# A change to a kernel

A Trainium2 kernel in Tile. Each change is traced through the code before it is run; then its result is given, and at the end why.

## The inputs

From the reference program:

~~~python
D_MODEL = 1024
BATCH = 1
SEQ = 256
DEPTH = 2
GRID_W = 64
CTX_LEN = 256
D_MIX = D_MODEL
NA_HEADS = 8
NA_HEAD_DIM = 64
NA_WIDTH = NA_HEADS * NA_HEAD_DIM
NA_KR = 8
NA_KC = 16
DN_HEAD_DIM = 128
DN_WIDTH = D_MIX - NA_WIDTH
DN_HEADS = DN_WIDTH // DN_HEAD_DIM
DN_CONV = 5
DN_CHUNK = 64
ROPE_THETA = 10000.0
D_FF_DENSE = 2816
N_EXPERTS = 8
TOP_K = 2
D_FF_EXPERT = 3584
N_DENSE = (DEPTH + 1) // 2
N_MOE = DEPTH // 2
DEEPNORM_ALPHA = (2.0 * DEPTH) ** 0.25
DEEPNORM_BETA = (8.0 * DEPTH) ** -0.25
P_IN = 3 * NA_WIDTH + 4 * DN_WIDTH + 4 * DN_HEADS
LN_EPS = 1e-5
RMS_EPS = 1e-6
kernel_name = 'hybrid_natten_gdn_moe_diffusion_block'
_drawn_inputs = setup_inputs
def setup_inputs(seed: int = 0) -> dict:
    key = jax.random.key(seed)
    ks = jax.random.split(key, 32)
    f32 = jnp.float32
    D = D_MODEL
    def nrm(k, shape, s):
        return jax.random.normal(k, shape, f32) * s
    dt = jnp.exp(jax.random.uniform(ks[9], (DEPTH, 2, DN_HEADS), f32, math.log(1e-3), math.log(1e-1)))
    return {
        'x': nrm(ks[0], (BATCH, SEQ, D), 1.0),
        'c': nrm(ks[1], (BATCH, D), 1.0),
        'ctx': nrm(ks[2], (BATCH, CTX_LEN, D), 1.0),
        'c_ctx': nrm(ks[3], (D,), 1.0),
        'w_mod': nrm(ks[4], (DEPTH, D, 6 * D), 0.5 * D ** -0.5),
        'b_mod': nrm(ks[5], (DEPTH, 6 * D), 0.02),
        'w_in': nrm(ks[6], (DEPTH, D, P_IN), D ** -0.5),
        'dn_conv_w': nrm(ks[7], (DEPTH, DN_CONV, 3 * DN_WIDTH), DN_CONV ** -0.5),
        'dn_a_log': jnp.log(jax.random.uniform(ks[8], (DEPTH, 2, DN_HEADS), f32, 1.0, 16.0)),
        'dn_dt_bias': dt + jnp.log(-jnp.expm1(-dt)),
        'dn_norm_g': 1.0 + nrm(ks[10], (DEPTH, DN_HEAD_DIM), 0.02),
        'na_rpb': nrm(ks[11], (DEPTH, NA_HEADS, 2 * NA_KR - 1, 2 * NA_KC - 1), 0.1),
        'na_out_g': 1.0 + nrm(ks[12], (DEPTH, NA_WIDTH), 0.02),
        'w_out': nrm(ks[13], (DEPTH, D_MIX, D), DEEPNORM_BETA * D_MIX ** -0.5),
        'ln1_g': 1.0 + nrm(ks[14], (DEPTH, D), 0.02),
        'ln1_b': nrm(ks[15], (DEPTH, D), 0.02),
        'ln2_g': 1.0 + nrm(ks[16], (DEPTH, D), 0.02),
        'ln2_b': nrm(ks[17], (DEPTH, D), 0.02),
        'ffn_w_gate': nrm(ks[18], (N_DENSE, D, D_FF_DENSE), D ** -0.5),
        'ffn_w_up': nrm(ks[19], (N_DENSE, D, D_FF_DENSE), D ** -0.5),
        'ffn_w_down': nrm(ks[20], (N_DENSE, D_FF_DENSE, D), DEEPNORM_BETA * D_FF_DENSE ** -0.5),
        'moe_router': nrm(ks[21], (N_MOE, D, N_EXPERTS), D ** -0.5),
        'moe_w_gate': nrm(ks[22], (N_MOE, N_EXPERTS, D, D_FF_EXPERT), D ** -0.5),
        'moe_w_up': nrm(ks[23], (N_MOE, N_EXPERTS, D, D_FF_EXPERT), D ** -0.5),
        'moe_w_down': nrm(ks[24], (N_MOE, N_EXPERTS, D_FF_EXPERT, D), DEEPNORM_BETA * D_FF_EXPERT ** -0.5),
    }
def setup_inputs(seed=0):
    import zlib
    import numpy as np
    out = dict(_drawn_inputs(seed))
    spreads = {}
    factors = {'b_mod': 3.564, 'dn_a_log': 4.161, 'dn_norm_g': 44.786, 'na_rpb': 8.0, 'na_out_g': 26.511}
    for name, (base, spread) in spreads.items():
        noise = np.random.default_rng([zlib.crc32(name.encode()), seed]).standard_normal(out[name].shape)
        drawn = base * np.exp(spread * noise) if base else spread * noise
        out[name] = __import__('jax').numpy.asarray(drawn.astype(out[name].dtype))
    for name, factor in factors.items():
        out[name] = (out[name] * factor).astype(out[name].dtype)
    return out
~~~

## The kernel

This version passes the check below. Parts that the changes do not touch are left out, as marked.

~~~python
import math
from contextlib import ExitStack
import numpy as np
import concourse.bass as bass
import concourse.tile as tile
from concourse import bacc, mybir
F32 = mybir.dt.float32
F32R = mybir.dt.float32r
I32 = mybir.dt.int32
AF = mybir.ActivationFunctionType
ALU = mybir.AluOpType
AX = mybir.AxisListType
PSUM = bass.MemoryType.PSUM
DRAM = bass.MemoryType.DRAM
P = 128
D = 1024
KD = D // P
FF = 2816
NFF = FF // P
FE = 3584
NE = 8
ALPHA = 4.0 ** 0.25
LN_EPS = 1e-5
RMS_EPS = 1e-6
NEG = -1e30
def run(*gens):
# ... lines 27 to 37 stand in the diff
        ]
    def pool(self, stack, name, bufs=1, side=None, space=None):
        kw = dict(name=name, bufs=bufs, reuse_waits="tile")
        if side:
            kw["side"] = side
        if space is not None:
            kw = dict(name=name, bufs=bufs, space=space)
        return stack.enter_context(self.tc.tile_pool(**kw))
    def mm(self, *a, **k):
        self.nc.tensor.matmul(*a, **k)
    def mm3(self, ps, ah, al, bh, bl, start, stop):
# ... lines 49 to 70 stand in the diff
    def s2(self, shape, dt=F32, name="s2"):
        return self.pt.tile(list(shape), dt, name=name, tag="t")
    def inp(self, shape, name):
        return self.big(shape, name=name)
# ... lines 75 to 78 left out
    def pst(self, tag, shape=(P, 512), name="ps"):
        if tag == "e":
            self.ne += 1
            tag = ("acc", "acc", "m")[self.ne % 3]
        kw = dict(bufs=dict(m=1, g=3).get(tag, 2))
        return self.ps.tile(list(shape), F32, name=name, tag=tag, **kw)
    def run(self):
        nc, tc, I = self.nc, self.tc, self.I
        with ExitStack() as top:
# ... lines 88 to 96 stand in the diff
            self.tri = (self.cst[:, 1], self.cst[:, 2])
# ... lines 98 to 106 stand in the diff
            self.mhalf = c.tile([P, 16], F32, name="mhalf")
            nc.vector.memset(self.mhalf, -0.5)
# ... lines 109 to 126 stand in the diff
                self.pd = self.pool(pre, "db", bufs=6)
                self.pa = self.pool(pre, "at", bufs=2)
# ... lines 129 to 142 stand in the diff
            self.moe(x1, ab)
    def mod_block(self, l, n):
# ... lines 145 to 156 stand in the diff
                )
        ev = self.s2([P, 512], name="mev")
        nc.scalar.copy(ev, acc)
        mt = self.pst("m", (P, 4, P), name="mt")
        for j in range(4):
            nc.tensor.transpose(mt[:, j], ev[:, j * P : (j + 1) * P], self.ident)
        sm = self.s2([P, 4, 2], name="msum")
        nc.vector.tensor_reduce(
            sm.unsqueeze(3), mt.rearrange("p j (g c) -> p j c g", g=4)[:, :, 0:2], AX.X, ALU.add
        )
        b = self.bm[:, l, 4 * n : 4 * n + 4].unsqueeze(2).broadcast_to([P, 4, 2])
        dst = self.mods[l][:, 4 * n : 4 * n + 4]
        if n // 2 in (1, 4):
            nc.vector.scalar_tensor_tensor(dst, sm, 1.0, b, ALU.add, ALU.add)
        else:
            nc.vector.tensor_tensor(dst, sm, b, ALU.add)
    def mod_next(self, n=1):
        for _ in range(n):
# ... lines 175 to 178 left out
    def xpose_mod(self, sc, sh, w, tiles, X):
        nc = self.nc
        s = slice(256 * w, 256 * w + 256)
        for k in range(KD):
            pt = self.pst("tp", (P, 256), name="xps")
            for i, t in enumerate(tiles):
                c = k % 4 * P
                nc.tensor.transpose(pt[:, i * P : (i + 1) * P], t[k // 4][:, c : c + P], self.ident)
            a, b = sc[:, k : k + 1], sh[:, k : k + 1]
            xf = self.s2([P, 256], name="xf")
            nc.vector.tensor_scalar(xf, pt, a, b, ALU.mult, ALU.add)
            hi, lo = X[k][0][:, s], X[k][1][:, s]
            nc.scalar.activation(hi, pt, AF.Identity, scale=a, bias=b)
            nc.vector.tensor_sub(lo, xf, hi.bitcast(F32))
            yield
    def mod_cols(self, l, ch, w):
        m = self.mods[l]
        return m[:, 8 * (ch + 1) : 8 * (ch + 2), w], m[:, 8 * ch : 8 * ch + 8, w]
# ... lines 197 to 203 left out
    def mixer(self, l, X, tail, keep=None):
        nc, tc, I = self.nc, self.tc, self.I
        last = l == 1
        NT = 2 if last else 4
        with ExitStack() as mx:
            C = self.pool(mx, f"c{l}")
# ... lines 210 to 238 left out
            def head(kind, h, hl, acc=None):
# ... lines 240 to 285 left out
                if kind == 1:
                    nc.any.tensor_copy(kT[h], tq)
                else:
                    qt = cv.rearrange("p s t -> p (s t)").rearrange("p (i c) -> p i c", i=4)
                    nc.any.tensor_copy(qt[:, 0:n], tq[:, 0:n])
# ... lines 291 to 297 stand in the diff
                        head(kind, 2 * pair + j, hl)
                        yield
            def decays(c0, c1, acc):
                for k in range(KD):
                    xh, xl = X[k]
# ... lines 303 to 357 left out
            NP = [four(4, f"NP{d}") for d in range(2)]
# ... lines 359 to 538 left out
            for n in plan["sub"]:
                next(t, None)
                fill(n)
            run(t)
# ... lines 543 to 553 stand in the diff
            per, credit = [plan["per"]], [0.0]
            def drive(*gens):
                gens = list(gens)
# ... lines 557 to 575 left out
            ms, xs = {w: [None] * KD for w in range(2)}, {}
            NA = lambda w: self.merge_na(w, na, gain, ms[w])
            DN = lambda w: self.merge_dn(w, odn, sz, sz_d, gain, ms[w])
            def W(w, tags=("acc", "g")):
                xs[w] = self.rows(self.x2_d if last else I["xtok"], (2 * w, 2 * w + 1))
                gr = self.row(l, 16, w, lambda hf: self.big(name="gr"))
                yield from self.merge_out(l, w, ms[w], xs[w], gr, tags)
# ... lines 583 to 589 stand in the diff
                out = self.merge_out_last(l, ms[0], xs, gr, x1)
                next(out)
                run(DN(0))
                run(out)
# ... lines 594 to 607 left out
        V[d, i] = [None, S0]
        end = sq == 0 and st == 1
# ... lines 610 to 628 left out
        V[d, i][0] = vn
# ... lines 630 to 729 left out
                st = self.st.tile([P, 4], F32, name="st", tag="st")
# ... lines 731 to 743 left out
                pt = self.pa.tile([P, 4, P], F32, name="pt", tag="a")
# ... lines 745 to 807 left out
        for hf in range(2):
# ... lines 809 to 816 left out
    def merge_out(self, l, w, ms, xs, gr, tags=("acc", "g")):
        st = [self.st.tile([P, 2, 6], F32, name="bst", tag="bst") for i in range(2)]
        tok = lambda i, k: [t[:, i * P : (i + 1) * P] for t in ms[k]]
        for hf in range(2):
# ... lines 821 to 837 left out
        st = [self.st.tile([P, 2, 6], F32, name="bst", tag="bst") for i in range(2)]
        tok = lambda i, k: [t[:, i * P : (i + 1) * P] for t in ms[k]]
        ws = [[], []]
# ... lines 841 to 849 left out
        for hf in range(2):
# ... lines 851 to 858 left out
    def residual(self, x, y, g, alpha, st=None):
# ... lines 860 to 865 left out
    def rows(self, src, tl, alloc=None):
        alloc = alloc or (lambda i, hf: self.big(name="xr"))
        xs = [[alloc(i, hf) for hf in range(2)] for i in tl]
        for i, x in zip(tl, xs):
            for hf in range(2):
                self.nc.sync.dma_start(x[hf], src[i][:, 512 * hf : 512 * hf + 512])
        return xs
# ... lines 873 to 887 left out
        gb = []
# ... lines 889 to 904 left out
        gb = self.ln_rows(l, which)
# ... lines 906 to 912 left out
    def ffn(self, X, tail):
        nc, I = self.nc, self.I
        m = self.mods[0]
        for half in range(2):
# ... lines 917 to 922 left out
                    H.append([tile(f"H{b}") for b in "hl"])
# ... lines 924 to 978 left out
        return X2, steps
    def moe(self, x1, ab):
        nc, tc, I = self.nc, self.tc, self.I
# ... lines 982 to 1010 stand in the diff
            lg = F.tile([P, 2, NE], F32, name="lg")
            for i in range(2):
                with tc.high_priority(offset=0 if i else tc.cur_priority - self.mark):
                    tok = slice(i * P, (i + 1) * P)
                    for hf in range(2):
                        pt = self.pst("tp", (P, 4, P), name="xps")
# ... lines 1017 to 1026 left out
                        self.mm(lpT[:, tok], rt[:, k], hT[:, k, tok], start=k == 0, stop=k == KD - 1)
                    v.tensor_copy(lgT[:, tok], lpT[:, tok])
                    nc.tensor.transpose(lp[:, i], lgT[:, tok], self.ident[0:NE, 0:NE])
                    for hf in range(2):
# ... lines 1031 to 1046 stand in the diff
            v.tensor_tensor(t4, lj, le, ALU.is_gt)
            v.tensor_add(t3, t3, t4)
            v.tensor_reduce(gate, t3, AX.X, ALU.add)
            v.tensor_scalar(sel, gate, 1.5, None, ALU.is_lt)
            pp = self.pst("e", (P, 3, NE), name="pp")
            self.mm(pp[:, 2], self.ones, sel[:, 0], start=True, stop=False)
            self.mm(pp[:, 2], self.ones, sel[:, 1], start=False, stop=True)
# ... lines 1054 to 1122 stand in the diff
            put_back(NE - 1)
            for i in range(2):
                bst = self.st.tile([P, 2, 6], F32, name="bst", tag="bst")
# ... lines 1126 to 1131 left out
                nc.gpsimd.tensor_tensor(mv[:, 1:2], mv[:, 1:2], self.mhalf[:, 0:1], ALU.pow)
                for hf, t in enumerate(ts):
                    v.scalar_tensor_tensor(t, t, mv[:, 0:1], gb[:, hf], ALU.subtract, ALU.mult)
# ... lines 1135 to 1144 stand in the diff
            return ((r[:, 1024 * j : 1024 * j + 1024], hl) for j, hl in enumerate(hls))
        hid = None
        for n in range(8):
# ... lines 1148 to 1154 stand in the diff
                if n == 0:
                    back()
# ... lines 1157 to 1207 stand in the diff
            first, last = k == 0, k == n - 1
            if rem == 32:
                g, first, last = g + 2 * (k % 2), k < 2, k >= n - 2
            self.mm(out[g * rem : (g + 1) * rem], x, w, start=first, stop=last, tile_position=(0, g * rem))
        def gateup(k0, parts):
            if k0 == 0:
                for w in range(0 if b0 else 2, 3 if rem else 2):
                    acc[w] = self.pst("e", name="ga")
# ... lines 1216 to 1222 stand in the diff
                    side(acc[2], w, k0 + q, KD, xr[:, k0 + q], r[:, 512 * q : 512 * q + 512])
# ... lines 1224 to 1238 stand in the diff
                if rem == 64:
                    nc.scalar.activation(sr[up], acc[2][0:64], AF.Silu)
                    nc.vector.tensor_tensor(sr[up], sr[up], acc[2][up], ALU.mult)
                else:
                    both = F2.tile([64, 512], F32, name="both", tag="sg")
# ... lines 1244 to 1252 left out
            return hh, hl, hr
        held = []
        def down(hid, k, part):
# ... lines 1256 to 1262 stand in the diff
                if rem == 64 or k % 2:
                    for kk, r in held:
                        for j in range(2):
# ... lines 1266 to 1334 stand in the diff
    cos, sin = np.zeros((256, 128), np.float32), np.zeros((256, 128), np.float32)
    for f, pos in enumerate((t // 64, t % 64)):
        ang = pos.astype(np.float32)[:, None] * inv
# ... lines 1338 to 1344 left out
def layout(i):
    ca = np.ascontiguousarray
    a = {}
    j = np.arange(P)
    tri = lambda m: m.astype(np.float32)
    lo = j[:, None] <= j[None, :]
    hi = j[:, None] >= j[None, :]
# ... lines 1352 to 1385 left out
    a["ln"] = ca(np.stack([i["ln1_g"], i["ln1_b"], i["ln2_g"], i["ln2_b"]]))
    gu = np.stack([i["ffn_w_gate"][0], i["ffn_w_up"][0]]).reshape(2, KD, P, NFF, P)
    a["w_gu"] = ca(gu.transpose(3, 2, 0, 1, 4)).reshape(NFF, P, 2048)
# ... lines 1389 to 1397 stand in the diff
    a["ad"] = ca(np.broadcast_to(ad[:, None], (2, P, 2, 8)))
    return a
def kernel(**inputs):
# ... lines 1401 to 1414 left out
~~~

## The check

Each version is built for the chip and then run in the instruction-level simulator with its race detector on. The run must end, and the outputs must be finite and agree with the reference within bounds. A version can fail by a data race, a semaphore race, a deadlock, NaN or inf, wrong values, a read of memory that it has not written, or a refusal by the build. The simulator fills memory that was never written with NaN and refuses most reads of bytes that still belong to an earlier tile. Tile gives a tile its slot at its first write; tiles of one tag take their slots in the order in which the code first writes them, while other ready work may be reordered; a deadlock over slots is found when the kernel is built.

## Change 1, to the kernel above

~~~diff
--- before.py
+++ after.py
@@ -27,11 +27,13 @@
     gens = list(gens)
     while gens:
         gens = [g for g in gens if next(g, gens) is None]
+TURNS = (0, 3, 1, 4, 2, 5, 6, 7)
+NS = 13
 class Kern:
     def __init__(self, tc, I, out):
         self.tc, self.nc, self.I, self.out = tc, tc.nc, I, out
         self.nload, self.nws, self.ne = 0, 0, 0
-        self.early, self.slots, self.wslots = [], [], []
+        self.early, self.slots, self.wslots, self.first = [], [], [], None
         self.plan = [
             dict(k=[0, 0, 1, 0], tri=[2, 0, 0, 0], sub=[2, 2, 1, 2, 1, 2, 3, 2], pre=0, per=1.25),
             dict(k=[0, 0, 1, 1], tri=[1, 0, 0, 0], sub=[1, 1, 1, 1, 0, 0, 0, 0], pre=0, per=1.3),
@@ -49,22 +51,22 @@
         self.mm(ps, ah, bl, start=start, stop=False)
         self.mm(ps, ah, bh, start=False, stop=False)
         self.mm(ps, al, bh, start=False, stop=stop)
-    def split(self, hi, lo, src, eng=None):
-        self.nc.scalar.copy(hi, src)
+    def split(self, hi, lo, src, eng=None, both=False):
+        eng.tensor_copy(hi, src) if both else self.nc.scalar.copy(hi, src)
         (eng or self.nc.vector).tensor_tensor(lo, src, hi.bitcast(F32), ALU.subtract)
     def load(self, src):
         if self.early:
             return self.early.pop(0)
         self.nload += 1
-        t = self.slots[self.nload % 6] if self.slots else self.raw.tile([P, 2048], F32, name="raw", tag="raw")
+        t = self.slots[self.nload % len(self.slots)] if self.slots else self.raw.tile([P, 2048], F32, name="raw", tag="raw")
         self.nc.sync.dma_start(t[:, 0 : src.shape[-1]], src)
         return t
-    def wsplit(self, r, w=2048, eng=(None, None)):
+    def wsplit(self, r, w=2048, eng=(None, None), both=False):
         for j in range((w + 1023) // 1024):
             n = min(1024, w - 1024 * j)
             self.nws += 1
             t = self.wslots[self.nws % 4] if self.wslots else self.wsp.tile([P, 2, 1024], F32R, name="ws", tag="ws")
-            self.split(t[:, 0, 0:n], t[:, 1, 0:n], r[:, j * 1024 : j * 1024 + n], eng[j])
+            self.split(t[:, 0, 0:n], t[:, 1, 0:n], r[:, j * 1024 : j * 1024 + n], eng[j], both)
             yield t[:, 0], t[:, 1]
     def big(self, shape=(P, 512), dt=F32, name="big"):
         return self.pb.tile(list(shape), dt, name=name, tag="b")
@@ -88,9 +90,15 @@
             self.const = c = self.pool(top, "const")
             self.dram = top.enter_context(tc.tile_pool(name="scr", bufs=1, space=DRAM))
             self.cst = c.tile([P, 5, P], F32, name="cst")
-            cT = c.tile([P, KD, 32], F32, name="cT")
+            self.st = self.pool(top, "st", bufs=4)
+            self.raw = self.pool(top, "raw", bufs=3)
+            self.wsp = self.pool(top, "wsp", bufs=2)
+            self.ps = self.pool(top, "ps", bufs=2, space=PSUM)
+            pre = top.enter_context(ExitStack())
+            early = self.pool(pre, "early")
+            cT = early.tile([P, KD, 32], F32, name="cT")
             nc.vector.memset(cT, 0.0)
-            craw = c.tile([P, KD, 2], F32, name="craw")
+            craw = early.tile([P, KD, 2], F32, name="craw")
             nc.scalar.dma_start(craw, I["c"])
             nc.scalar.dma_start(self.cst, I["cst"])
             self.ident = self.cst[:, 0]
@@ -98,9 +106,9 @@
             self.stri = (self.cst[:, 3], self.cst[:, 4])
             nc.scalar.activation(cT[:, :, 0:2], craw, AF.Silu)
             self.cT = cT
-            self.bm = c.tile([P, 2, 48], F32, name="bm")
+            self.bm = early.tile([P, 2, 48], F32, name="bm")
             nc.scalar.dma_start(self.bm, I["b_mod"])
-            self.rope = c.tile([P, 2, 2, 128], F32, name="rope")
+            self.rope = early.tile([P, 2, 2, 128], F32, name="rope")
             self.lnT = c.tile([P, 4, 2, KD], F32, name="lnT")
             nc.scalar.dma_start(self.lnT, I["lnT"])
             self.mods = [c.tile([P, 48, 2], F32, name=f"mod{l}") for l in range(2)]
@@ -109,18 +117,14 @@
             one = c.tile([P, 1], F32, name="one")
             nc.vector.memset(one, 1.0)
             self.ones = one.broadcast_to([P, P])
-            self.pads = [c.tile([P, 2, 260], F32, name=f"pad{i}") for i in range(2)]
+            self.pads = [early.tile([P, 2, 260], F32, name=f"pad{i}") for i in range(2)]
             for t in self.pads:
                 nc.vector.memset(t[:, :, 0:2], 0.0)
                 nc.vector.memset(t[:, :, 258:260], 0.0)
             self.x1_d = self.dram.tile([4, P, D], F32, name="x1d")
             self.x2_d = self.dram.tile([4, P, D], F32, name="x2d")
-            self.st = self.pool(top, "st", bufs=4)
-            self.raw = self.pool(top, "raw", bufs=3)
-            self.wsp = self.pool(top, "wsp", bufs=2)
-            self.ps = self.pool(top, "ps", bufs=2, space=PSUM)
             self.mod_queue = [(0, n) for n in range(4, 12)] + [(1, n) for n in range(12)]
-            with ExitStack() as pre:
+            with pre:
                 self.pb = self.pool(pre, "big", bufs=48)
                 self.pt = self.pool(pre, "tr", bufs=7)
                 self.pc = self.pool(pre, "ch", bufs=4)
@@ -129,14 +133,19 @@
                 self.pr = self.pool(pre, "ro", bufs=2)
                 X = self.xtiles()
                 xt = [[self.big(name="xt") for _ in range(2)] for i in range(4)]
-                for i in range(4):
-                    for hf in range(2):
-                        nc.scalar.dma_start(xt[i][hf], I["xtok"][i][:, 512 * hf : 512 * hf + 512])
                 nc.gpsimd.dma_start(self.rope, I["rope"])
-                for n in (0, 2, 1, 3):
-                    self.mod_block(0, n)
-                for w in range(2):
-                    run(self.xpose_mod(*self.mod_cols(0, 0, w), w, xt[2 * w : 2 * w + 2], X))
+                steps = [self.xpose_mod(*self.mod_cols(0, 0, w), w, xt[2 * w : 2 * w + 2], X) for w in range(2)]
+                for hf in range(2):
+                    for n in (hf, 2 + hf):
+                        self.mod_block(0, n)
+                    for j in ((0, 1), ())[hf]:
+                        for i in range(4):
+                            nc.sync.dma_start(xt[i][j], I["xtok"][i][:, 512 * j : 512 * j + 512])
+                        if j == 0:
+                            self.first = list(self.wsplit(self.load(I["w_in"][0, 2]), eng=[nc.gpsimd] * 2))
+                    for _ in range(4):
+                        for t in steps:
+                            next(t)
                 X2, tail = self.mixer(0, X, None)
                 X, tail = self.ffn(X2, tail)
                 x1, ab = self.mixer(1, X, tail, top)
@@ -145,12 +154,18 @@
         nc = self.nc
         acc = self.pst("m", name="mps")
         for half in range(2):
-            r = self.load(self.I["w_mod"][l, n, half])
+            src = self.I["w_mod"][l, n, half].rearrange("p (k c) -> p k c", k=4)
+            if l == 0 and n in (0, 2):
+                r = [self.big(name="mw") for kk in range(4)]
+                for kk, t in enumerate(r):
+                    nc.sync.dma_start(t, src[:, kk])
+            else:
+                r = self.load(self.I["w_mod"][l, n, half]).rearrange("p (k c) -> k p c", k=4)
             for kk in range(4):
                 self.mm(
                     acc[32 * kk : 32 * kk + 32],
                     self.cT[:, half * 4 + kk],
-                    r[:, kk * 512 : (kk + 1) * 512],
+                    r[kk],
                     start=half == 0,
                     stop=half == 1,
                     tile_position=(0, 32 * kk),
@@ -291,7 +306,9 @@
                     spill(q_d, h, n, qt)
             def heads(kind):
                 for pair in range(2):
-                    hls = self.wsplit(self.load(I["w_in"][l, 2 * kind + pair]), eng=[nc.gpsimd] * 2 if kind == 1 else lo)
+                    hls, self.first = self.first, None
+                    if hls is None:
+                        hls = self.wsplit(self.load(I["w_in"][l, 2 * kind + pair]), eng=[nc.gpsimd] * 2 if kind == 1 else lo)
                     if l == 0:
                         self.mod_next()
                     for j, hl in enumerate(hls):
@@ -543,11 +560,11 @@
             blocks_in()
             lo[1] = nc.gpsimd
             ux.close()
-            late = self.pool(mx, f"late{l}")
             if last:
                 x1 = self.pool(keep, "x1", side="right").tile([P, 2, D], F32, name="x1")
                 na = [self.big(name="na") for _ in range(NT)]
             else:
+                late = self.pool(mx, "late")
                 na = [late.tile([P, 512], F32, name=f"na{i}") for i in range(NT)]
             fill(plan["pre"])
             S, V = {}, {}
@@ -583,7 +600,7 @@
             while not done[0 if last else 1]:
                 fill(1)
             if last:
-                xs = self.rows(self.x2_d, range(2), lambda i, hf: late.tile([P, 512], F32, name=f"xr{i}{hf}"))
+                xs = self.rows(self.x2_d, range(2), lambda i, hf: x1[:, i, 512 * hf : 512 * hf + 512])
                 gr = self.row(l, 16, 0, lambda hf: self.big(name="gr"))
                 ab = self.mod_of_norm(1, 0, 1, 3, 0)
                 run(NA(0), F)
@@ -982,29 +999,29 @@
         v = nc.vector
         with ExitStack() as st:
             F = self.pool(st, "e")
-            ex = st.enter_context(ExitStack())
-            F2 = self.pool(ex, "e2", bufs=2)
-            self.raw2 = self.pool(ex, "raw2", bufs=3)
-            self.wsp2 = self.pool(ex, "wsp2", bufs=2)
+            F2 = self.pool(st, "e2", bufs=2)
+            raw2 = [self.pool(st, f"raw{j}") for j in range(3, NS)]
+            wsp2 = self.pool(st, "wsp2", bufs=2)
             rt = F.tile([P, KD, NE], F32, name="rt")
             nc.sync.dma_start(rt, I["router"])
-            before = F.tile([P, NE, NE], F32, name="before")
-            nc.sync.dma_start(before, I["before"])
-            iota = F.tile([P, 768], F32, name="iota")
+            cons = F.tile([P, NE + 3, NE], F32, name="cons")
+            nc.sync.dma_start(cons, I["cons"])
+            before = cons[:, 0:NE]
+            iota = F.tile([P, 640], F32, name="iota")
             nc.sync.dma_start(iota, I["iota"])
-            gb = F.tile([P, 4, 512], F32, name="gb", tag="x2")
-            for j in range(4):
-                row = I["ln"][j // 2, 1:2, 512 * (j % 2) : 512 * (j % 2) + 512]
-                nc.sync.dma_start(gb[:, j], row.broadcast_to([P, 512]))
-            self.slots = [p.tile([P, 2048], F32, name="raw", tag="raw") for p in [self.raw] * 3 + [self.raw2] * 3]
-            self.wslots = [p.tile([P, 2, 1024], F32R, name="ws", tag="ws") for p in [self.wsp] * 2 + [self.wsp2] * 2]
+            r = [p.tile([P, 2048], F32, name="raw", tag="raw") for p in [self.raw] * 3 + raw2]
+            self.slots = [r[3], r[-1], r[-2], r[1], r[2], r[0], *r[-3:3:-1]]
+            self.wslots = [p.tile([P, 2, 1024], F32R, name="ws", tag="ws") for p in [self.wsp] * 2 + [wsp2] * 2]
             self.nload, self.nws = 0, 0
-            early = [self.load(I["m_gu"][0, n, w, h]) for n, h, w in np.ndindex(2, 2, 2) if n + h < 2][:6]
-            hT = F.tile([P, KD, 256], F32, name="hT", tag="x0")
-            xe = [[F.tile([P, KD, 256], F32R, name=f"xe{j}{i}", tag=f"x{2 * i + j}") for j in range(2)] for i in range(2)]
-            th = F.tile([P, 2, D], F32R, name="th")
-            tl = F.tile([P, 2, D], F32R, name="tl")
-            gy = F.tile([P, 3, 512], F32, name="gy")
+            early = self.load_ahead(0)
+            gb = [[F2.tile([P, 512], F32, name="gb", tag=t) for hf in range(2)] for t in ("hh", "hl")]
+            for j, hf in np.ndindex(2, 2):
+                nc.sync.dma_start(gb[j][hf], I["ln"][j, 1:2, 512 * hf : 512 * hf + 512].broadcast_to([P, 512]))
+            hT = F.tile([P, KD, 256], F32, name="hT", tag="x")
+            xe = F.tile([P, 2, KD, P], F32R, name="xe", tag="x")
+            xe = [xe[:, j] for j in range(2)]
+            ht = F.tile([P, 2, D], F32, name="ht")
+            gy = F.tile([P, 2, 512], F32, name="gy")
             lpT = self.pst("e", (NE, 256), name="lpT")
             lgT = F.tile([NE, 256], F32, name="lgT")
             lp = self.pst("e", (P, 2, NE), name="lp")
@@ -1031,16 +1048,15 @@
                         pt = self.pst("tp", name="xps")
                         for c in range(4):
                             nc.tensor.transpose(pt[:, c * P : (c + 1) * P], hT[:, 4 * hf + c, tok], self.ident)
-                        s = slice(512 * hf, 512 * hf + 512)
-                        self.split(th[:, i, s], tl[:, i, s], pt)
-            split = [list(self.wsplit(r, eng=[nc.gpsimd] * 2)) for r in early[0:2]]
+                        dst = ht[:, i, 512 * hf : 512 * hf + 512]
+                        nc.scalar.copy(dst, pt) if hf else v.tensor_copy(dst, pt)
             v.tensor_copy(lg, lp)
             t3 = F2.tile([P, 2, NE, NE], F32, name="t3", tag="sg")
             t4 = F2.tile([P, 2, NE, NE], F32, name="t4", tag="sr")
             lj = lg.unsqueeze(2).broadcast_to([P, 2, NE, NE])
             le = lg.unsqueeze(3).broadcast_to([P, 2, NE, NE])
-            sel = F.tile([P, 2, NE], F32, name="sel")
-            gate = F.tile([P, 2, NE], F32, name="gate")
+            V = F.tile([P, 8, NE], F32, name="V")
+            pos, sel, gate = (V[:, 2 * j : 2 * j + 2] for j in (1, 2, 3))
             sm = F.tile([P, 2, 4], F32, name="sm")
             v.tensor_tensor(t3, lj, le, ALU.is_equal)
             v.tensor_tensor(t3, t3, before.unsqueeze(1).broadcast_to([P, 2, NE, NE]), ALU.mult)
@@ -1054,69 +1070,123 @@
             self.mm(pp[:, 0], self.stri[1], sel[:, 0], start=True, stop=True)
             self.mm(pp[:, 1], self.stri[1], sel[:, 1], start=True, stop=False)
             self.mm(pp[:, 1], self.ones, sel[:, 0], start=False, stop=True)
-            cnt = F.tile([P, NE], I32, name="cnt")
-            v.tensor_copy(cnt, pp[:, 2])
-            pos = F.tile([P, 2, 2, NE], F32, name="pos")
-            v.tensor_copy(pos[:, 0], pp[:, 0:2])
-            ns = [nc.values_load(cnt[0:1, e : e + 1], min_val=0, max_val=256) for e in range(NE)]
-            def pick(e):
-                oh = F2.tile([P, 2, 256], F32R, name="oh", tag="oh")
+            cnt = F.tile([P, 1], I32, name="cnt")
+            v.tensor_copy(cnt, pp[:, 2, 0:1])
+            v.tensor_copy(pos, pp[:, 0:2])
+            v.tensor_copy(V[:, 0], pp[:, 2])
+            ns = nc.values_load(cnt[0:1, 0:1], min_val=0, max_val=256)
+            self.which = [0] * NE
+            pos = [pos, None]
+            def pick(e, part=0):
+                oh = F2.tile([P, 2, P], F32, name="oh", tag="oh", bufs=1)
                 for i in range(2):
-                    pe, se = pos[:, 0, i, e : e + 1], sel[:, i, e : e + 1]
-                    v.tensor_scalar(oh[:, i], iota[:, 0:256], pe, se, ALU.is_equal, ALU.mult)
-                self.gather(xe[e % 2], th, tl, oh, 192)
+                    pe, se = pos[part][:, i, e : e + 1], sel[:, i, e : e + 1]
+                    v.tensor_scalar(oh[:, i], iota[:, 0:P], pe, se, ALU.is_equal, ALU.mult)
+                for q in range(4):
+                    gp = self.pst("e", (P, 2, P), name="gp")
+                    for c in range(2):
+                        k = 2 * q + c
+                        for i in range(2):
+                            self.mm(gp[:, c], ht[:, i, k * P : (k + 1) * P], oh[:, i], start=i == 0, stop=i == 1)
+                    self.split(*(t[:, 2 * q : 2 * q + 2] for t in xe), gp)
             Y = [self.pst("g", name=f"y{j}") for j in range(3)]
-            for y in Y:
-                v.tensor_scalar(y, tl[:, 1, 0:512].bitcast(F32), 0.0, None, ALU.mult)
-            ogT = [F.tile([P, 3, 256], F32, name=f"ogT{j}") for j in range(2)]
+            ogT = F.tile([P, 3, 256], F32R, name="ogT")
             def put_back(e):
-                ye = F2.tile([P, 3, 512], F32, name="yes", tag="ye", bufs=1)
-                for j in (2, 0, 1):
-                    v.tensor_tensor(ye[:, j], Y[j], gy[:, j], ALU.mult)
+                ye = {}
+                for j, tl, th in ((2, "sr", "og"), (0, "sg", "sr"), (1, "sg", "yh")):
+                    yl = F2.tile([P, 512], F32R, name="yl", tag=tl)
+                    yh = F2.tile([P, 512], F32R, name="yh", tag=th, bufs=2 if th == "sr" else 1)
+                    self.split(yh, yl, Y[j])
+                    ye[j] = yh, yl
                 for i in range(2):
                     tok = slice(i * P, i * P + P)
                     for hf in range(2):
                         sp = self.pst("tp", name="sp")
-                        self.mm(sp, ogT[e % 2][:, 1 + hf, tok], ye[:, 2], start=True, stop=False)
-                        self.mm(sp, ogT[e % 2][:, 0, tok], ye[:, hf], start=False, stop=True)
+                        for n, (o, y) in enumerate((o, y) for o, j in ((1 + hf, 2), (0, hf)) for y in ye[j]):
+                            self.mm(sp, ogT[:, o, tok], y, start=n == 0, stop=n == 3)
                         ya = x1[:, i, 512 * hf : 512 * hf + 512]
+                        v.scalar_tensor_tensor(sp, sp, gate[:, i, e : e + 1], gy[:, hf], ALU.mult, ALU.mult)
                         v.tensor_add(ya, ya, sp)
             pick(0)
+            for y in Y:
+                x = xe[1][:, 4:8].bitcast(F32)
+                v.tensor_scalar(y.rearrange("p (a b) -> p a b", a=4), x, 0.0, None, ALU.mult)
             self.row(1, 40, 0, lambda hf: gy[:, hf])
-            nc.gpsimd.memset(gy[:, 2], 0.0)
-            v.tensor_scalar(pos[:, 1], pos[:, 0], -float(P), None, ALU.add)
             v.tensor_reduce(sm[:, :, 0:1], lg, AX.X, ALU.max)
             v.tensor_tensor(gate, lg, sm[:, :, 0:1].broadcast_to([P, 2, NE]), ALU.subtract)
             nc.scalar.activation(gate, gate, AF.Exp)
+            for t in self.wslots:
+                nc.gpsimd.tensor_copy(t[:, 0, 0:1], gate[:, 1, 0:1])
+            split = [list(self.wsplit(r, eng=[None, nc.gpsimd])) for r in early[0:2]]
             v.tensor_tensor(gate, gate, sel, ALU.mult)
             v.tensor_reduce(sm[:, :, 1:2], gate, AX.X, ALU.add)
             v.reciprocal(sm[:, :, 2:3], sm[:, :, 1:2])
             v.tensor_tensor(gate, gate, sm[:, :, 2:3].broadcast_to([P, 2, NE]), ALU.mult)
-            for i in range(2):
-                x = x1[:, i].rearrange("p (j c) -> p j c", j=2)
-                nc.gpsimd.tensor_tensor(x, x, gb[:, 0:2], ALU.mult)
-                nc.gpsimd.tensor_tensor(x, x, gb[:, 2:4], ALU.add)
+            key = F.tile([P, NE], F32, name="key")
+            rank = F.tile([P, NE], F32, name="rank")
+            turn = F.tile([P, NE, NE], F32, name="turn")
+            t5 = F2.tile([P, NE, NE], F32, name="t5", tag="sr")
+            v.tensor_tensor(key, V[:, 0], cons[:, NE], ALU.add)
+            kj = key.unsqueeze(1).broadcast_to([P, NE, NE])
+            ke = key.unsqueeze(2).broadcast_to([P, NE, NE])
+            v.tensor_tensor(turn, kj, ke, ALU.is_equal)
+            v.tensor_tensor(turn, turn, before, ALU.mult)
+            v.tensor_tensor(t5, kj, ke, ALU.is_gt)
+            v.tensor_add(turn, turn, t5)
+            v.tensor_reduce(rank, turn, AX.X, ALU.add)
+            rj = rank.unsqueeze(1).broadcast_to([P, NE, NE])
+            v.tensor_tensor(turn, rj, cons[:, NE + 1].unsqueeze(2).broadcast_to([P, NE, NE]), ALU.is_equal)
+            v.tensor_copy(V[:, 1], cons[:, NE + 2])
+            t6 = F2.tile([P, 8, NE, NE], F32, name="t6", tag="sg")
+            ordered = F.tile([P, 8, NE], F32, name="ordered")
+            full = [P, 8, NE, NE]
+            v.tensor_tensor(t6, V.unsqueeze(2).broadcast_to(full), turn.unsqueeze(1).broadcast_to(full), ALU.mult)
+            v.tensor_reduce(ordered, t6, AX.X, ALU.add)
+            later = F.tile([P, 2, NE], F32, name="later")
+            v.tensor_scalar(later, ordered[:, 2:4], -float(P), None, ALU.add)
+            numbers = F.tile([P, 2, NE], I32, name="numbers")
+            v.tensor_copy(numbers, ordered[:, 0:2])
+            pos, sel, gate = [ordered[:, 2:4], later], ordered[:, 4:6], ordered[:, 6:8]
+            for i, hf in np.ndindex(2, 2):
+                x = x1[:, i, 512 * hf : 512 * hf + 512]
+                nc.gpsimd.tensor_tensor(x, x, gb[0][hf], ALU.mult)
+                nc.gpsimd.tensor_tensor(x, x, gb[1][hf], ALU.add)
             nc.gpsimd.tensor_scalar(x1, x1, ALPHA, None, ALU.mult)
-            nc.gpsimd.memset(xe[1][0][:, 0, 0:1].bitcast(F32), 0.0)
             for e in range(NE):
-                ahead = lambda: pick(e + 1) if e + 1 < NE else None
+                if e:
+                    ns = nc.values_load(numbers[0:1, 0, e : e + 1], min_val=0, max_val=256)
+                if e + 1 < NE:
+                    self.which[e + 1] = nc.values_load(
+                        numbers[0:1, 1, e + 1 : e + 2], engines=[mybir.EngineType.SP], min_val=0, max_val=NE - 1
+                    )
+                ear = ([self.slots[(42 * e + i + 1) % NS] for i in range(NS)], [] if e else split)
                 back = lambda: put_back(e - 1) if e else None
-                ear = ([], []) if e else (early, split)
-                few = lambda *a: self.expert_few(e, ear, *a, F2, xe[e % 2], Y, ogT[e % 2], ahead, back, gate, pos, iota, gy)
-                with tc.If(ns[e] <= 64) as cmp:
+                def ahead(w, e=e):
+                    if e + 1 < NE:
+                        self.load_ahead(e + 1) if w else pick(e + 1)
+                def again(w):
+                    if w:
+                        self.nload = 42 * e
+                        self.load_ahead(e)
+                    else:
+                        pick(e, 1)
+                def few(b0, rem, ear=ear, ahead=ahead, back=back, part=0):
+                    self.expert(e, ear, b0, rem, F2, xe, Y, ogT, ahead, back, sel, pos[part:], iota, ht)
+                with tc.If(ns <= 64) as cmp:
                     few(0, 64)
                 with cmp.Else():
-                    with tc.If(ns[e] <= P) as cmp:
+                    with tc.If(ns <= P) as cmp:
                         few(P, 0)
                     with cmp.Else():
-                        with tc.If(ns[e] <= P + 32) as cmp:
+                        with tc.If(ns <= P + 32) as cmp:
                             few(P, 32)
                         with cmp.Else():
-                            with tc.If(ns[e] <= P + 64) as cmp:
+                            with tc.If(ns <= P + 64) as cmp:
                                 few(P, 64)
                             with cmp.Else():
-                                self.expert_many(e, ear, F2, xe[e % 2], Y, ogT[e % 2], ahead, back, th, tl, gate, gy, x1)
-            gb = self.slots[0].rearrange("p (j c) -> p j c", j=4)
+                                few(P, 0, ahead=again)
+                                few(P, 0, (ear[0], []), back=lambda: put_back(e), part=1)
+            gb = self.slots[(self.nload + 1) % NS].rearrange("p (j c) -> p j c", j=4)
             for j in range(4):
                 row = I["ln"][2 + j // 2, 1:2, 512 * (j % 2) : 512 * (j % 2) + 512]
                 nc.sync.dma_start(gb[:, j], row.broadcast_to([P, 512]))
@@ -1135,10 +1205,19 @@
                 for hf, t in enumerate(ts):
                     v.scalar_tensor_tensor(t, t, mv[:, 1:2], gb[:, 2 + hf], ALU.mult, ALU.add)
                     nc.sync.dma_start(self.out[0, i * P : (i + 1) * P, 512 * hf : 512 * hf + 512], t)
+    def source(self, name, e, *at):
+        a = self.I[name]
+        if not e:
+            return a[(0, *at)]
+        return a[(bass.ds(self.which[e], 1), *at)].rearrange("o p c -> (o p) c")
+    def load_ahead(self, e):
+        gu = [self.source("m_gu", e, n, w, h) for n, h, w in np.ndindex(3, 2, 2)]
+        src = gu[:8] + [self.source("m_dn", e, j) for j in range(2)] + gu[8:]
+        return [self.load(a) for a in src[:NS]]
     def expert_chunks(self, e, early, gateup, act, down, spread, ahead, back, split=True):
         I = self.I
         self.early, done = list(early[0]), list(early[1])
-        self.nload, self.nws = len(early[0]), 0
+        self.nload, self.nws = 42 * e + len(early[0]), 0
         def parts(src):
             r = self.load(src)
             hls = iter(done.pop(0)) if done and split else self.wsplit(r) if split else iter([None, None])
@@ -1148,7 +1227,7 @@
             nxt = None
             if n < 7:
                 for half in range(2):
-                    gu = [parts(I["m_gu"][e, n, w, half]) for w in range(2)]
+                    gu = [parts(self.source("m_gu", e, n, w, half)) for w in range(2)]
                     for j in range(2):
                         gateup(4 * half + 2 * j, [next(g) for g in gu])
                 nxt = act()
@@ -1157,51 +1236,47 @@
                 if n == 3:
                     spread()
             else:
-                ahead()
+                ahead(0)
             if hid is not None:
                 for j2 in range(2):
-                    for j, part in enumerate(parts(I["m_dn"][e, 2 * (n - 1) + j2])):
+                    for j, part in enumerate(parts(self.source("m_dn", e, 2 * (n - 1) + j2))):
                         down(hid, 4 * (n - 1) + 2 * j2 + j, part)
             hid = nxt
-    def gather(self, xe, th, tl, oh, w):
-        for j, src in enumerate((th, tl)):
-            for q in range(4):
-                gp = self.pst("e", (P, 2, 256), name="gp")
-                for c in range(2):
-                    k = 2 * q + c
-                    for i in range(2):
-                        self.mm(gp[:, c], src[:, i, k * P : (k + 1) * P], oh[:, i], start=i == 0, stop=i == 1)
-                dst = xe[j][:, 2 * q : 2 * q + 2, 0:w]
-                if j == 0:
-                    self.nc.scalar.copy(dst, gp[:, :, 0:w])
-                else:
-                    self.nc.vector.tensor_copy(dst, gp[:, :, 0:w])
-    def expert_few(self, e, early, b0, rem, F2, xe, Y, ogT, ahead, back, gate, pos, iota, gy):
+        ahead(1)
+    def expert(self, e, early, b0, rem, F2, xe, Y, ogT, ahead, back, sel, pos, iota, ht):
         nc = self.nc
         nr = 3 if rem else 1
-        if not rem or not b0:
-            nc.gpsimd.memset(ogT[:, 1:3] if b0 else ogT[:, 0], 0.0)
         if rem:
             xr = F2.tile([P, KD, rem], F32, name="xr", tag="xr", bufs=1)
-            nc.vector.tensor_add(xr, xe[0].bitcast(F32)[:, :, b0 : b0 + rem], xe[1].bitcast(F32)[:, :, b0 : b0 + rem])
+            if b0:
+                oh = F2.tile([P, 2, P], F32, name="oh", tag="oh", bufs=1)
+                for i in range(2):
+                    pe, se = pos[1][:, i, e : e + 1], sel[:, i, e : e + 1]
+                    nc.vector.tensor_scalar(oh[:, i, 0:rem], iota[:, 0:rem], pe, se, ALU.is_equal, ALU.mult)
+                gp = self.pst("e", (P, KD, rem), name="gp")
+                for k in range(KD):
+                    for i in range(2):
+                        self.mm(gp[:, k], ht[:, i, k * P : (k + 1) * P], oh[:, i, 0:rem], start=i == 0, stop=i == 1)
+                nc.scalar.copy(xr, gp)
+            else:
+                nc.vector.tensor_add(xr, *(t.bitcast(F32)[:, :, 0:rem] for t in xe))
         def spread():
+            if not rem or not b0:
+                nc.gpsimd.memset((ogT[:, 1:3] if b0 else ogT[:, 0]).bitcast(F32), 0.0)
             og = F2.tile([P, 3, 2, P], F32, name="og", tag="og", bufs=1)
             for i in range(2):
-                pe, ge = pos[:, 0, i, e : e + 1], gate[:, i, e : e + 1]
+                pe, se = pos[0][:, i, e : e + 1], sel[:, i, e : e + 1]
                 if b0:
-                    nc.vector.tensor_scalar(og[:, 0, i], iota[:, 0:P], pe, ge, ALU.is_equal, ALU.mult)
+                    nc.vector.tensor_scalar(og[:, 0, i], iota[:, 0:P], pe, se, ALU.is_equal, ALU.mult)
                 for r in range(1, nr):
-                    c0 = P + P * r + 256 * (rem == 64)
-                    pr = pos[:, b0 // P, i, e : e + 1]
-                    nc.vector.tensor_scalar(og[:, r, i], iota[:, c0 : c0 + P], pr, ge, ALU.is_equal, ALU.mult)
+                    c0 = P * r + 256 * (rem == 64)
+                    pr = pos[b0 // P][:, i, e : e + 1]
+                    nc.vector.tensor_scalar(og[:, r, i], iota[:, c0 : c0 + P], pr, se, ALU.is_equal, ALU.mult)
             for r in range(0 if b0 else 1, nr):
                 ot = self.pst("tp", (P, 256), name="ot")
                 for i in range(2):
                     nc.tensor.transpose(ot[:, i * P : (i + 1) * P], og[:, r, i], self.ident)
                 nc.vector.tensor_copy(ogT[:, r], ot)
-            for g in range(P // rem if rem else 0):
-                s = slice(g * rem, (g + 1) * rem)
-                nc.any.tensor_copy(gy[s, 2], gy[s, g % 2])
         acc = {}
         y, yr = Y[0:2], Y[2]
         def side(out, g, k, n, x, w):
@@ -1216,7 +1291,7 @@
             for w, (r, hl) in enumerate(parts if b0 else ()):
                 for q in range(2):
                     k, s = k0 + q, slice(512 * q, 512 * q + 512)
-                    x = [t[:, k, 0:P] for t in xe]
+                    x = [t[:, k] for t in xe]
                     self.mm3(acc[w], *x, hl[0][:, s], hl[1][:, s], k == 0, k == KD - 1)
             for q in range(2 if rem else 0):
                 for w, (r, hl) in enumerate(parts):
@@ -1224,15 +1299,15 @@
         def act():
             hh = hl = hr = None
             if b0:
-                hh = F2.tile([P, 4, 256], F32R, name="hh", tag="hh")
-                hl = F2.tile([P, 4, 256], F32R, name="hl", tag="hl")
+                hh = F2.tile([P, 4, P], F32R, name="hh", tag="hh")
+                hl = F2.tile([P, 4, P], F32R, name="hl", tag="hl")
                 sg = F2.tile([P, 512], F32, name="sg", tag="sg")
                 nc.scalar.activation(sg, acc[0], AF.Silu)
                 nc.vector.tensor_tensor(sg, sg, acc[1], ALU.mult)
                 tp = self.pst("tp", (P, 4, P), name="htp")
                 for j in range(4):
                     nc.tensor.transpose(tp[:, j], sg[:, j * P : (j + 1) * P], self.ident)
-                self.split(hh[:, :, 0:P], hl[:, :, 0:P], tp)
+                self.split(hh, hl, tp)
             if rem:
                 sr = F2.tile([P, 512], F32, name="sr", tag="sr")
                 up = slice(rem, 2 * rem)
@@ -1256,7 +1331,7 @@
             r, hl = part
             for j in range(2 if b0 else 0):
                 c = slice(512 * j, 512 * j + 512)
-                h = [t[:, k % 4, 0:P] for t in hid[0:2]]
+                h = [t[:, k % 4] for t in hid[0:2]]
                 self.mm3(y[j], *h, hl[0][:, c], hl[1][:, c], k == 0, k == 27)
             if rem:
                 held.append((k, r))
@@ -1266,69 +1341,6 @@
                             side(yr, j, kk, 28, hid[2][:, kk % 4], r[:, 512 * j : 512 * j + 512])
                     held.clear()
         self.expert_chunks(e, early, gateup, act, down, spread, ahead, back, split=b0 > 0)
-    def expert_many(self, e, early, F2, xe, Y, ogT, ahead, back, th, tl, gate, gy, yacc):
-        nc = self.nc
-        gb = F2.tile([P, 256], F32, name="gb", tag="og", bufs=1)
-        oh = F2.tile([P, 2, 256], F32R, name="oh", tag="oh")
-        for i in range(2):
-            nc.vector.tensor_copy(oh[:, i, i * P : (i + 1) * P], self.ident)
-            nc.vector.tensor_scalar(oh[:, i, (1 - i) * P : (2 - i) * P], self.ident, 0.0, None, ALU.mult)
-        self.gather(xe, th, tl, oh, 256)
-        xh, xl = xe
-        def spread():
-            nc.gpsimd.memset(ogT, 0.0)
-            gp = self.pst("tp", (P, 256), name="gbp")
-            for i in range(2):
-                gi = gate[:, i, e : e + 1].broadcast_to([P, P])
-                self.mm(gp[:, i * P : (i + 1) * P], gi, self.ident, start=True, stop=True)
-            nc.vector.tensor_copy(gb, gp)
-        acc = {}
-        y = []
-        def passes(out, wh, wl, ah, al, first, last):
-            self.mm(out, wh, al, start=first, stop=False, skip_group_check=True)
-            self.mm(out, wh, ah, start=False, stop=False, skip_group_check=True)
-            self.mm(out, wl, ah, start=False, stop=last, skip_group_check=True)
-        def gateup(k0, parts):
-            if k0 == 0:
-                for w in range(2):
-                    acc[w] = [self.pst(("e", "tp")[w * j], (P, 2, 256), name="ga") for j in range(2)]
-            for w, (_, hl) in enumerate(parts):
-                for q in range(2):
-                    k = k0 + q
-                    for j in range(4):
-                        s = slice(512 * q + P * j, 512 * q + P * j + P)
-                        passes(acc[w][j // 2][:, j % 2], hl[0][:, s], hl[1][:, s], xh[:, k], xl[:, k],
-                               k == 0 and j % 2 == 0, k == KD - 1 and j % 2 == 1)
-        def act():
-            hh = F2.tile([P, 4, 256], F32R, name="hh", tag="hh")
-            hl = F2.tile([P, 4, 256], F32R, name="hl", tag="hl")
-            for j in range(2):
-                sg = F2.tile([P, 2, 256], F32, name="sg", tag="sg")
-                nc.scalar.activation(sg, acc[0][j], AF.Silu)
-                nc.vector.tensor_tensor(sg, sg, acc[1][j], ALU.mult)
-                self.split(hh[:, 2 * j : 2 * j + 2], hl[:, 2 * j : 2 * j + 2], sg)
-            return hh, hl
-        def down(hid, k, part):
-            hl = part[1]
-            if k == 0:
-                y.extend([t.rearrange("p (a b) -> p a b", a=2) for t in Y] + [self.pst("tp", (P, 2, 256), name="ym")])
-            for c in range(KD):
-                s = slice(P * c, P * c + P)
-                passes(y[c // 2][:, c % 2], hl[0][:, s], hl[1][:, s], hid[0][:, k % 4], hid[1][:, k % 4],
-                       k == 0 and c % 2 == 0, k == 27 and c % 2 == 1)
-        self.expert_chunks(e, early, gateup, act, down, spread, ahead, back)
-        for c in range(4):
-            t = F2.tile([P, 2, 256], F32, name="yg", tag="sg")
-            nc.vector.tensor_tensor(t, y[c], gb.unsqueeze(1).broadcast_to([P, 2, 256]), ALU.mult)
-            yt = self.pst("e", (P, 2, 2, P), name="yt")
-            for i in range(2):
-                for j in range(2):
-                    nc.tensor.transpose(yt[:, i, j], t[:, j, i * P : (i + 1) * P], self.ident)
-            u = F2.tile([P, 2, 256], F32, name="yu", tag="sg")
-            g2 = gy[:, c // 2, 256 * (c % 2) : 256 * (c % 2) + 256].unsqueeze(1).broadcast_to([P, 2, 256])
-            nc.vector.tensor_tensor(u, yt.rearrange("p i j c -> p i (j c)"), g2, ALU.mult)
-            ya = yacc[:, :, 256 * c : 256 * c + 256]
-            nc.vector.tensor_add(ya, ya, u)
 def rope_tables():
     t = np.arange(256)
     inv = (10000.0 ** (-np.arange(32, dtype=np.float32) / np.float32(32))).astype(np.float32)
@@ -1389,9 +1401,10 @@
     a["w_dn"] = ca(i["ffn_w_down"][0].reshape(2, 11, P, 2, 512).transpose(0, 3, 2, 1, 4)).reshape(2, 2, P, 11 * 512)
     a["router"] = ca(i["moe_router"][0].reshape(KD, P, NE).transpose(1, 0, 2))
     e = np.arange(NE)
-    a["before"] = ca(np.broadcast_to(tri(e[None, :] < e[:, None]), (P, NE, NE)))
+    extra = np.stack([1000.0 * (e == 0), TURNS, e]).astype(np.float32)
+    a["cons"] = ca(np.broadcast_to(np.concatenate([tri(e[None, :] < e[:, None]), extra]), (P, NE + 3, NE)))
     io = [np.where(j // rem % 2 == h, j % rem, -999) for rem in (32, 64) for h in range(2)]
-    a["iota"] = ca(np.broadcast_to(np.concatenate([np.arange(256)] + io).astype(np.float32), (P, 768)))
+    a["iota"] = ca(np.broadcast_to(np.concatenate([np.arange(P)] + io).astype(np.float32), (P, 640)))
     mg = np.stack([i["moe_w_gate"][0], i["moe_w_up"][0]], 1).reshape(NE, 2, 2, 4, P, 7, 512)
     a["m_gu"] = ca(mg.transpose(0, 5, 1, 2, 4, 3, 6)).reshape(NE, 7, 2, 2, P, 2048)
     a["m_dn"] = ca(i["moe_w_down"][0].reshape(NE, 14, 2, P, D).transpose(0, 1, 3, 2, 4)).reshape(NE, 14, P, 2048)
~~~

### Trace

1. Hunks in order.
 - `TURNS`, `NS = 13`, `self.first`; `split`/`wsplit` gain `both`; `load` uses `% len(self.slots)`.
 - Pools st/raw/wsp/ps move ahead of `pre`; cT, craw, bm, rope and pads go to pool `early`, inside `pre`.
 - Prologue: xt loads move to the SP queue, mod blocks and `xpose_mod` interleave, `self.first` holds split w_in[0,2].
 - `mod_block`: four `mw` big tiles for (0,0) and (0,2), else `r[kk]` of a rearranged raw tile.
 - `heads` takes `self.first`; `late` exists only for l=0; last-layer `xs` rows land in x1.
 - `moe`: 13 raw slots, `ht` F32, one `xe`, one `ogT`, `V`, ordering of experts, `which` registers for DMA, `put_back` with hi/lo.
 - `expert` replaces the few/many pair; the `cons` and `iota` inputs change.

2. Prologue indices. `n in (hf, 2 + hf)`: hf=0 writes mod columns 0..3 and 8..11, and four `next(t)` use k=0..3 of `sh` (0..7) and `sc` (8..15). hf=1 writes 4..7 and 12..15, then k=4..7. `for j in ((0, 1), ())[hf]` loads both halves of xt during hf=0, so t[1] is written before k=4. Each generator gets 8 steps for 8 yields, with no statement after the last. Closed.

3. Does `mod_block` read the right weights? `src[:, kk]` is columns 512kk..512kk+511, and `"p (k c) -> k p c"` then `r[kk]` is the same slice. `mw` adds at most 8 big tiles of 48, and each dies at its matmul. Closed.

4. Can `self.first` hold both ws buffers and block? w_in[0,2] means 2*kind+pair=2, so kind 1, pair 0, and its engine choice matches kind 1. Until `heads`, the printed code makes no further `wsplit`; the mod blocks only use raw (3 buffers). Which kind mixer runs first is in left-out lines. On the printed lines nothing conflicts.

5. Pool `early` closes with `pre`. Do cT, bm, rope or pads live on? Their printed readers run in the mixer and mod blocks; `moe` uses cst, mods, mhalf, which stay in `c`. `pre` is also registered on `top`, but is empty by then.

6. x1 as destination of `xs`: `rows` calls `alloc(i, hf)` with i=0,1, covering x1 whole. Previously separate tiles fed `merge_out_last`, whose body is left out. Elementwise use in place orders itself through Tile's tracking.

7. Slots. `r[-3:3:-1]` is r10..r4, seven tiles; with r3, r12, r11, r1, r2, r0 that is 13 distinct. `load_ahead(0)` takes nload 1..13: 8 gate/up, 2 down, 3 of n=2. Consumption is n=0: 4, n=1: 4, then m_dn 0 and 1, then n=2. The order is the same, and (n,h,w) agrees with half, then w.
 One expert consumes 28+14=42. `self.nload = 42 * e + len(early[0])` starts at 13 for e=0; 29 further loads end at 42, then `ahead(1)` loads 43..55. `ear` for e=1 is slots[(42+i+1)%13], the same. For e=3: 126+13 to 168, next from 169; it agrees. For e=7 `ahead(1)` does nothing, nload=336 and gb takes slot 337%13=12. Closed.

8. Overflow path: `again(0)` picks part 1 after the last gateup; `again(1)` resets nload to 42e and reloads 13 tiles; the second `few` starts with the same `ear`. Its `back` puts the first half back at n==0, before `spread` rewrites ogT at n==3 and before the first `down` (n=1) rewrites Y. Tokens 128..255 use `later`. Closed.

9. One `xe`, one `ogT`: `pick(e+1)` runs at n=7, after the last gateup at n=6, and `xr` is made at the start. `put_back(e-1)` at n==0 precedes `spread`. `xe` shares tag "x" with hT, whose readers (router matmuls, transposes) come earlier in the code than `pick(0)`. No cycle.

10. Tags in `put_back`: sr holds yl2 and yh0, sg holds yl0 and yl1, og yh2, yh yh1. All fit 2, 2, 1, 1 and are read last by the matmuls after. The `sg`/`sr` of the preceding `act` are consumed inside it on the printed lines. Closed.

11. Ordering math. `rank[e]` counts larger keys plus equal ones with j<e; expert 0 gets +1000, so rank 0, and TURNS[0]=0. This agrees with `pick(0)` and expert 0 being used before the reordering. `ordered[v,r]` sums V[v,j]·(rank[j]==TURNS[r]), a permutation. All eight rows of V are written: counts, ids, pos, sel, normalised gate. `numbers[0:1, 1, e+1]` feeds the SP register before the If that uses it.

12. Read before write: `Y` is set to 0·xe, and xe is finite after `pick(0)`. For (0,64), ogT[:,0] is zeroed and rows 1,2 written; for (P,0), rows 1..2 are zeroed and 0 written; with both, all three are written. `oh` in `expert` is read only in 0:rem. iota offsets 128r + 256 for rem=64 stay within 640.

13. Legality: `scalar_tensor_tensor(sp, sp, ...)` has one PSUM tensor input and a 4-byte PSUM output, legal by the PSUM page of the Trainium skill. gp of [P,8,64] is 2048 bytes, one bank; its groups run one after another, so a later `first_mm` clearing bits harms no open group. GpSimd touches only SBUF (wslots, ogT and x1 among others).

14. Space: raw 106496, ws 32768, x1 8192, F about 28832, F2 24576 plus perhaps 2048 for the left-out `hr`, const about 3700. The sum is near 206600 of about 212,800, with st's small tiles besides. The Trainium skill's SBUF page gives about 208 KiB usable. It fits, with about 5 KiB left.

15. Weights DMA'd in one If and read in the next: tile tracking must carry the dependency over the block edge; both accesses name the same slot tiles, which Tile tracks. The Trainium skill does not say how a dependency is carried over a block edge.

16. Nothing traced fails. The riskiest access is the read in expert e+1 of slots filled by `ahead(1)` under a register address, closed by `ear` using `(42 * e + i + 1) % NS`. The forecast is a pass, with doubt left for the left-out mixer lines.

Verdict before the run: it passes the check (chance of passing: 75 in 100).

### Result

The version passed the check.

## Why change 1 passed

A near version was refused by the build:

~~~text
AssertionError: memset: ap has dtype dt.float32r, which MEMSET cannot write (the compiler back end fails NEFF generation with NCC_IXCG864, an ISA check); memset a float32 bitcast of the access pattern instead, ap.bitcast(dt.float32), which fills it with the constant's float32 bits (a float32r matmul truncates the low 12 mantissa bits of whatever the tile holds)
  line 1174, in few: self.expert(e, ear, b0, rem, F2, xe, Y, ogT, ahead, back, sel, pos[part:], iota, ht)
  line 1343, in expert: self.expert_chunks(e, early, gateup, act, down, spread, ahead, back, split=b0 > 0)
  line 1237, in expert_chunks: spread()
  line 1265, in spread: nc.gpsimd.memset(ogT[:, 1:3] if b0 else ogT[:, 0], 0.0)
~~~

From that version to this one:

~~~diff
--- before.py
+++ after.py
@@ -1263,5 +1263,5 @@
         def spread():
             if not rem or not b0:
-                nc.gpsimd.memset(ogT[:, 1:3] if b0 else ogT[:, 0], 0.0)
+                nc.gpsimd.memset((ogT[:, 1:3] if b0 else ogT[:, 0]).bitcast(F32), 0.0)
             og = F2.tile([P, 3, 2, P], F32, name="og", tag="og", bufs=1)
             for i in range(2):
~~~

The place that could most easily break is the zero fill of `ogT`. The old code allocated it as `F32`, so `nc.gpsimd.memset(ogT[:, 1:3] if b0 else ogT[:, 0], 0.0)` was legal. The change allocates `F.tile([P, 3, 256], F32R, name="ogT")`, because `put_back` now multiplies it with the `F32R` tiles `yh` and `yl`, and it moves the fill into `spread`.

The message states the rule: MEMSET cannot write an access pattern of dtype float32r, and a float32 bitcast must be filled instead. The near version kept the bare view and was refused in `spread`, reached from `few` and `expert_chunks`. This version writes `(ogT[:, 1:3] if b0 else ogT[:, 0]).bitcast(F32)`. The bytes are the same; zero is exact when a float32r matmul drops low mantissa bits.

The fill must exist at all because `put_back` always reads all three rows of `ogT`, while `spread` writes only row 0 when `rem` is 0 and only rows 1 and 2 when `b0` is 0.

The expert prefetch also holds: 42 loads per expert, 13 ahead, and `ear` names the same slots.

The trace in hindsight. The outcome is right, but the deciding legality was not tested: step 12 covers that `ogT` is fully written and step 13 lists its Pool access as SBUF, yet neither looks at the memset's dtype.

Step 3 is false: "`mw` adds at most 8 big tiles of 48". `mod_block` takes 4 tiles for each of 2 halves, for n=0 and n=2, so 16 are allocated; with the 8 `xt` tiles that is 24, still below 48 apart from what `xtiles` takes.

The recounts of slots (42, 13, 168, 336, slot 12), columns, iota bounds and bytes hold. Steps 4, 6 and 10 rested partly on left-out lines, step 15 on Tile's handling of block edges. The result settles those doubts only for the build and for the paths that this run took in the simulator; the chip is not run.

To carry over. When a change turns a tile from `F32` to `F32R` for a matmul, check every write to that tile, memsets above all: the builder refuses a memset of the bare `F32R` view, and its message has the fill go through `bitcast(F32)`.
